# A change to a kernel

A Trainium2 kernel in raw Bass. Each change is traced through the code before it is run; then its result is given, and at the end why.

## The inputs

From the reference program:

~~~python
D_MODEL = 1024
BATCH = 1
SEQ = 1024
DEPTH = 1
CHUNK = 64
NORM_EPS = 1e-6
HG_HEADS = 4
HG_DK = 128
HG_DV = 128
HG_KEY = HG_HEADS * HG_DK
HG_VAL = HG_HEADS * HG_DV
GLA_HEADS = 4
GLA_DK = 64
GLA_DV = 128
GLA_KEY = GLA_HEADS * GLA_DK
GLA_VAL = GLA_HEADS * GLA_DV
GLA_RANK = 16
GLA_TAU = 16.0
ML_HEADS = 4
ML_DK = 64
ML_DV = 128
ML_KEY = ML_HEADS * ML_DK
ML_VAL = ML_HEADS * ML_DV
CONV_K = 4
D_MIX = HG_VAL + GLA_VAL + ML_VAL
SEGMENTS = (
    ("hg_q", HG_KEY), ("hg_f", HG_KEY), ("hg_i", HG_VAL), ("hg_z", HG_VAL),
    ("gla_q", GLA_KEY), ("gla_k", GLA_KEY), ("gla_v", GLA_VAL), ("gla_a", GLA_RANK), ("gla_z", GLA_VAL),
    ("ml_q", ML_KEY), ("ml_k", ML_KEY), ("ml_v", ML_VAL), ("ml_i", ML_HEADS), ("ml_f", ML_HEADS),
    ("ml_o", ML_VAL), ("ml_z", ML_VAL),
)
N_IN = (3 * HG_KEY + HG_VAL) - HG_KEY + HG_VAL + (2 * GLA_KEY + 2 * GLA_VAL + GLA_RANK) + (2 * ML_KEY + 3 * ML_VAL + 2 * ML_HEADS)
_first_inputs = first_inputs
RET_HEADS = 4
def setup_inputs(seed=0):
    out = dict(first_inputs(seed))
    for name, value in second_inputs(seed + 1).items():
        if name != "x":
            out[name + "_2"] = value
    for name, value in third_inputs(seed + 2).items():
        if name != "x":
            out[name + "_3"] = value
    return out
def setup_inputs(seed=0):
    import zlib
    import numpy as np
    out = dict(_drawn_inputs(seed))
    spreads = {}
    factors = {}
    for name, (base, spread) in spreads.items():
        noise = np.random.default_rng([zlib.crc32(name.encode()), seed]).standard_normal(out[name].shape)
        drawn = base * np.exp(spread * noise) if base else spread * noise
        out[name] = jnp.asarray(drawn.astype(out[name].dtype))
    for name, factor in factors.items():
        out[name] = (out[name] * factor).astype(out[name].dtype)
    return out
~~~

## The kernel

This version passes the check below. Parts that the changes do not touch are left out, as marked.

~~~python
from contextlib import ExitStack
import numpy as np
import concourse.bass as bass
from concourse import mybir
from concourse.alu_op_type import AluOpType as ALU
ACT = mybir.ActivationFunctionType
F32 = mybir.dt.float32
F32R = mybir.dt.float32r
U32 = mybir.dt.uint32
P = 128
T = 1024
D = 1024
KD = D // P
C = 128
NCH = T // C
# ... lines 16 to 19 left out
    at, out = 0, {}
# ... lines 21 to 24 left out
class Chain:
    def __init__(self, eng, sem, base=0):
        self.eng, self.sem, self.base, self.k = eng, sem, base, 0
    def __call__(self, ins):
        self.k += 1
        ins.then_inc(self.sem, 1)
        self.eng.wait_ge(self.sem, self.base + self.k)
    def ends(self, per):
        assert self.k == per, (self.k, per)
def wait_alone(eng, sem, value, passed):
    eng.wait_ge(sem, value)
    eng.sem_inc(passed, 1)
# ... lines 37 to 40 left out
def flat(ap):
    return ap.rearrange("p a t -> p (a t)")
def chunks(ap, n=NCH):
    return ap.rearrange("p (c t) -> p c t", c=n)
class Stage:
# ... lines 46 to 57 left out
    def sb(self, name, shape, dt=F32):
        return self.ctx.enter_context(self.nc.sbuf_tensor(f"{self.name}_{name}", shape, dt, side=self.side))
    def sem(self, name):
        self.sems.append(self.nc.alloc_semaphore(f"{self.name}_{name}"))
        return self.sems[-1]
# ... lines 63 to 72 left out
def pair(core, n):
    return core.ps[:, n * T:(n + 1) * T]
def project_half(pe, out, w, h, half, m=P, c0=0, nk=KD):
    t = slice(half * 512, half * 512 + 512)
    for k in range(nk):
        ins = pe.matmul(out[0:m, t], w[:, k * P + c0:k * P + c0 + m], h[:, k, t], start=(k == 0), stop=(k == nk - 1))
    return ins
def project_features(pe, out, w, h, m=P, c0=0, nk=KD):
    for half in range(2):
        ins = project_half(pe, out, w, h, half, m, c0, nk)
# ... lines 83 to 86 left out
        ins = pe.matmul(o, h[:, k, c * C:c * C + C], w[:, k * P:k * P + P],
                        start=(k == 0), stop=(k == nk - 1 and bias is None))
    if bias is not None:
        ins = pe.matmul(o, ones[0:1, :], bias, start=False, stop=True)
# ... lines 91 to 93 left out
        ins = project_chunk(pe, out, w, h, c, ones, bias, nk)
# ... lines 95 to 105 left out
    def __init__(self, core, st, name, pair_n, wt, first, places, kinds, ring=2, proj=None, before=0):
        self.proj, self.before = proj, before
        self.core, self.wt, self.first, self.places = core, wt, first, places
# ... lines 109 to 111 left out
        self.stored = [st.sem(f"{name}_stored{s}") for s in range(ring)]
        self.kept = st.sem(name + "_kept")
# ... lines 114 to 120 left out
    def load(self, sp, u):
        fixed = isinstance(u, int)
        for i in range(self.n):
            at = (u * self.n + self.first + i) * P if fixed else sp.snap(u * (self.n * P) + (self.first + i) * P)
            if not fixed or u * self.n + i >= self.ring:
                sp.wait_ge(self.done, u * self.n + (i + 1 - self.ring))
            src = self.wt[at:at + P, :] if fixed else self.wt[bass.ds(at, P), :]
            sp.dma_start(self.w[:, i % self.ring, :], src).then_inc(self.loaded[i % self.ring], 16)
    def multiply(self, pe, u, i, part=0, parts=1):
        s, (layout, _, bias) = i % self.ring, self.kinds[i]
# ... lines 131 to 159 left out
        s, (layout, func, bias) = i % self.ring, self.kinds[i]
# ... lines 161 to 165 left out
        park, first, stride = self.places[i]
        at = u * (stride * P) + first * P
        dst = park[at:at + P, :] if isinstance(u, int) else park[bass.ds(act.snap(at), P), :]
# ... lines 169 to 175 left out
def places(dram, n, first=0):
# ... lines 177 to 182 left out
        loaded = [st.sem(f"x_loaded{s}") for s in range(ring)]
        turned, kept = st.sem("turned"), st.sem("kept")
# ... lines 185 to 208 left out
def rms_norm(core, name, src, gain, dst, eps=NORM_EPS, park=None, halves=None, stream=None, loads=()):
# ... lines 210 to 281 left out
    def __init__(self, st, y, nk, ring, halves=None):
        self.y, self.nk, self.ring = y, nk, ring
        self.y_hi, self.y_lo = halves or [st.sb(n, [P, nk, T], F32R) for n in ("y_hi", "y_lo")]
        self.w = st.sb("w", [P, ring, nk * P])
        self.w_hi, self.w_lo = (st.sb(n, [P, ring, nk * P], F32R) for n in ("w_hi", "w_lo"))
        self.loaded = [st.sem(f"w_loaded{s}") for s in range(ring)]
        self.w_rounded, self.w_cut, self.y_rounded, self.y_cut, self.done, self.passed = (
            st.sem(n) for n in ("w_rounded", "w_cut", "y_rounded", "y_cut", "projected", "cut_passed"))
    def load(self, sp, wt, first, count):
        for s in range(self.ring):
            sp.dma_start(self.w[:, s, :], wt[(first + s) * P:(first + s + 1) * P, :]).then_inc(self.loaded[s], 16)
        with sp.Fori(1, count // self.ring) as i:
            for s in range(self.ring):
                self.load_next(sp, wt, first, i, s)
    def load_next(self, sp, wt, first, i, s):
        at = sp.snap(i * (self.ring * P) + (first + s) * P)
# ... lines 298 to 319 left out
    def round_y(self, act, loaded=None):
        for k in range(self.nk):
            if loaded is not None:
                act.wait_ge(loaded[k], 16)
            act.activation(self.y_hi[:, k, :], self.y[:, k % self.y.shape[1], :], ACT.Copy).then_inc(self.y_rounded, 1)
    def cut_y(self, eng):
        for k in range(self.nk):
            eng.wait_ge(self.y_rounded, k + 1)
            eng.tensor_tensor(self.y_lo[:, k, :], self.y[:, k % self.y.shape[1], :], self.y_hi[:, k, :], ALU.subtract) \
                .then_inc(self.y_cut, 1)
# ... lines 330 to 348 left out
    def __init__(self, core, st, y, nk, wt, dst, pairs=(0, 1), halves=None):
        self.wt, self.dst, self.out = wt, dst, [pair(core, n) for n in pairs]
        self.proj, self.added = SplitProjection(st, y, nk, 2, halves), st.sem("added")
    def load(self, sp):
        self.proj.load(sp, self.wt, 0, KD)
# ... lines 354 to 374 left out
    RING = 2
    def __init__(self, st, wt, y_hi, y_lo):
        self.wt, self.y_hi, self.y_lo = wt, y_hi, y_lo
        self.w = st.sb("w", [P, self.RING, D])
        self.w_hi, self.w_lo = (st.sb(n, [P, self.RING, D], F32R) for n in ("w_hi", "w_lo"))
        self.loaded = [st.sem(f"w_loaded{s}") for s in range(self.RING)]
        self.rounded, self.cut, self.done, self.passed = (st.sem(n) for n in ("w_rounded", "w_cut", "w_done", "w_passed"))
    def load(self, sp, k, u=0, per=0):
        fixed = isinstance(u, int)
        if not fixed or k >= self.RING:
            sp.wait_ge(self.cut, u * per + (k + 1 - self.RING))
        at = (u * per + k) * P if fixed else sp.snap(u * (per * P) + k * P)
        src = self.wt[at:at + P, :] if fixed else self.wt[bass.ds(at, P), :]
        sp.dma_start(self.w[:, k % self.RING, :], src).then_inc(self.loaded[k % self.RING], 16)
    def cut_tile(self, pool, k, u=0, per=0):
        s = k % self.RING
        w, hi, lo = self.w[:, s, :], self.w_hi[:, s, :], self.w_lo[:, s, :]
        if not isinstance(u, int) or k >= self.RING:
            pool.wait_ge(self.done, u * (4 * per) + 4 * (k + 1 - self.RING))
        wait_alone(pool, self.loaded[s], u * (16 * per // self.RING) + 16 * (k // self.RING + 1), self.passed)
        pool.tensor_copy(hi, w).then_inc(self.rounded, 1)
        pool.wait_ge(self.rounded, u * per + (k + 1))
        pool.tensor_tensor(lo, w, hi, ALU.subtract).then_inc(self.cut, 1)
# ... lines 398 to 406 left out
        y_hi, y_lo = halves
        for half in range(2):
# ... lines 409 to 415 left out
    def multiply_part(self, pe, out, k, part, halves, y_cut=None):
        nk = KD // 2
        for n, (half, ky, t, w, y, start, stop) in enumerate(self.passes(k % self.RING, halves, nk, part)):
# ... lines 419 to 426 left out
        for n, (part, (half, _, t, w, y, start, stop)) in enumerate(todo):
# ... lines 428 to 437 left out
        for n, (half, ky, t, w, y, start, stop) in enumerate(self.passes(k % self.RING, halves or (self.y_hi, self.y_lo))):
# ... lines 439 to 451 left out
    def __init__(self, core, st, stream, pair_n, base, before, kinds, places, ring=2):
        self.core, self.stream, self.out, self.slots = core, stream, pair(core, pair_n), 2 * ring
        self.n, self.first, self.per = len(kinds), base + before, before + len(kinds)
        self.kinds, self.places = kinds, places
        self.sb = st.sb("fill_out", [P, 2 * ring, 512])
        self.kept, self.passed = st.sem("fill_kept"), st.sem("fill_passed")
        self.stored = [st.sem(f"fill_stored{s}") for s in range(self.slots)]
# ... lines 459 to 468 left out
        i, half, s = n // 2, n % 2, n % self.slots
        (func, bias), (park, first, stride) = self.kinds[i], self.places[i]
# ... lines 471 to 475 left out
        at = act.snap(u * (stride * P) + first * P)
# ... lines 477 to 486 left out
        sg, first_other, second_other = (st.sb(n, [P, 2, T]) for n in ("sg", "rw", "sb"))
        loaded = [st.sem("loaded0"), st.sem("loaded1")]
        added, gated, g_ready, joined, back_loaded = (st.sem(n) for n in ("added", "gated", "g_ready", "joined", "back_loaded"))
# ... lines 490 to 530 left out
def out_projection(core, name, y, nk, wt, dst, halves=None):
# ... lines 532 to 554 left out
        stored = [st.sem(f"stored{s}") for s in range(ring)]
# ... lines 556 to 587 left out
        self.shifted, self.exped, self.step = st.sem("lb_shifted"), st.sem("lb_exped"), st.sem("lb_step")
# ... lines 589 to 595 left out
    def finish(self, dve):
        step = Chain(dve, self.step)
        dve.wait_ge(self.exped, 1)
        step(dve.reciprocal(self.one[:, :], self.e[:, :]))
        step(dve.tensor_tensor(self.e[:, :], self.e[:, :], self.one[:, :], ALU.mult))
        step(dve.tensor_tensor(self.lb, self.e[:, :], self.e[:, :], ALU.subtract))
        step(dve.tensor_scalar(self.om, self.lb, -1.0, 1.0, ALU.mult, ALU.add))
class Gates:
    H = 4
    def __init__(self, core, st, stream, w_a2, gl, rows_dram, room, scratch):
        self.core, self.stream, self.w_a2, self.gl, self.rows_dram = core, stream, w_a2, gl, rows_dram
        H = self.H
# ... lines 608 to 616 left out
        self.pre, self.out = pair(core, 0), [pair(core, 0), pair(core, 3)]
    def load(self, sp):
        sp.dma_start(self.wa2[64:80, :], self.w_a2).then_inc(self.a2_loaded, 16)
# ... lines 620 to 630 left out
        core, step = self.core, Chain(act, self.act_step)
# ... lines 632 to 634 left out
        step(act.activation(self.mag, self.mag, ACT.Exp, scale=-1.0))
        act.activation(self.mag, self.mag, ACT.Ln, bias=1.0).then_inc(self.softened, 1)
# ... lines 637 to 641 left out
    def finish(self, act):
        act.wait_ge(self.b_ready, 1)
        act.activation(self.eb, self.b, ACT.Exp)
        act.activation(self.m, self.m, ACT.Exp, scale=-1.0)
        act.activation(self.ke, self.ke, ACT.Exp).then_inc(self.exped, 1)
        act.wait_ge(self.exped, 1)
        for n, r in enumerate((self.b, self.ip, self.ke, self.m, self.eb)):
            act.dma_start(self.rows_dram[n * self.H:(n + 1) * self.H, :], r).then_inc(self.stored, 16)
        act.wait_ge(self.stored, 16 * 5)
    def combine(self, dve, freed):
        core, gl, H = self.core, self.gl, self.H
        step = Chain(dve, self.dve_step)
# ... lines 654 to 678 left out
        last = chunks(self.b)[:, :, C - 1:C].to_broadcast([H, NCH, C])
# ... lines 680 to 685 left out
def hg_branch(core, stream, d, gl, level_mask, fill_kinds, fill_places, parts, y, room):
    units, order = 4, ["f", "q", "v", "z"]
# ... lines 688 to 692 left out
    with Stage(core.nc, "hg") as st:
# ... lines 694 to 704 left out
        A, B = [pair(core, 0), pair(core, 1)], pair(core, 2)
# ... lines 706 to 830 left out
            def exponents(l):
                be, bo = level_views(b[:, :], l)
                ee, eo = level_views(ex[:, l % 2, :], l)
                m = 1 << l
                ref = be[:, :, m - 1:m].to_broadcast([P, T // (2 * m), m])
                dve.tensor_tensor(ee, ref, be, ALU.subtract)
                dve.tensor_tensor(eo, bo, ref, ALU.subtract).then_inc(S["expo_ready"], 1)
            def keep(n, u):
                wait_alone(dve, S["level_done"], u * (LEVELS + 1) + (n + 1), S["passed"])
                src, dst = chunks(A[n % 2]), chunks(att[:, :])
                if n == 0:
                    ins = dve.tensor_tensor(dst, src, per_chunk(core.ident[:, :]), ALU.mult)
                else:
                    ins = dve.copy_predicated(dst, bits(level_mask[:, n - 1, :]), src)
                ins.then_inc(S["att_kept"], 1)
                dve.wait_ge(S["att_kept"], u * (LEVELS + 1) + (n + 1))
# ... lines 847 to 890 left out
def gla_branch(core, stream, base, source, gl, level_mask, fill_kinds, fill_places, parts, y):
# ... lines 892 to 895 left out
    with Stage(core.nc, "gla") as st:
# ... lines 897 to 908 left out
        A, B = [pair(core, 0), pair(core, 1)], pair(core, 2)
# ... lines 910 to 1030 left out
            def exponents(l):
                be, bo = level_views(b[:, :], l)
                ee, eo = level_views(ex[:, l % 2, :], l)
                m = 1 << l
                ref = be[:, :, m - 1:m].to_broadcast([P, T // (2 * m), m])
                dve.tensor_tensor(ee, ref, be, ALU.subtract)
                dve.tensor_tensor(eo, bo, ref, ALU.subtract).then_inc(S["expo_ready"], 1)
# ... lines 1038 to 1132 left out
def mlstm_branch(core, stream, base, source, rows_dram, x_park, y, x, y_ml):
    units, nsub, H = 2, 2, 4
    PARTS = [12, 12, 10, 8, 8, 14]
# ... lines 1136 to 1138 left out
    with Stage(core.nc, "ml") as st:
# ... lines 1140 to 1155 left out
        A, B, F = [pair(core, 0), pair(core, 1)], pair(core, 2), pair(core, 3)
# ... lines 1157 to 1162 left out
            def tile(n):
                return source[n * P:(n + 1) * P, :]
# ... lines 1165 to 1203 left out
            def fill(u, part):
                for n in range(ends[part], ends[part + 1]):
                    i = u * tiles + n // 16
                    stream.multiply(pe, F, base + i, begin=n % 16 * 3, end=n % 16 * 3 + 3, free=(S["added"], 2 * i + 1),
                                    y_cut=S["y_cut"] if i == 0 else None)
# ... lines 1209 to 1447 left out
CW = 31
# ... lines 1449 to 1452 left out
    def tile(name, n):
        s = SEG2[name][0] + n * P
        return s, s + P
# ... lines 1456 to 1543 left out
def retention_branch(core, wt, d, halves):
    order = ["q0", "q1", "k0", "k1", "v0", "v1", "v2", "v3", "g0", "g1", "g2", "g3"]
    nt, units, NV = len(order), RH, RDV // P
    with Stage(core.nc, "ret") as st:
# ... lines 1548 to 1563 left out
        A, B = pair(core, 0), [pair(core, 2), pair(core, 3)]
# ... lines 1565 to 1789 left out
class GatedProjection:
# ... lines 1791 to 1797 left out
    def load(self, sp):
# ... lines 1799 to 1825 left out
    def add(self, dve, i, s, accumulate):
        out, sg = flat(self.dst[:, bass.ds(2 * i + s, 1), :]), self.sg[:, s, :]
# ... lines 1828 to 1867 left out
def conv_norm_and_projection(core, uT, gate, stage, *projection):
    with Stage(core.nc, "cnorm") as st:
        gp = GatedProjection(core, st, stage, *projection)
        mean_done, centred, squared, summed, rooted, scaled, activated, dve_step = (st.sem(n) for n in (
# ... lines 1872 to 1932 left out
def block_2(core, d):
    with Stage(core.nc, "b2") as st:
# ... lines 1935 to 1937 left out
        gate = st.sb("gate", [P, KD, T])
# ... lines 1939 to 1949 left out
SBW, SSH, RWW = 512, 16, 512
# ... lines 1951 to 1955 left out
    def tile(name, n):
        s = SEG3[name][0] + n * P
        return s, min(s + P, SEG3[name][1])
# ... lines 1959 to 1967 left out
def columns_3(i):
    cw, cb, mu = i["conv_w_3"][0], i["conv_b_3"][0], i["rw_mu_3"][0]
# ... lines 1970 to 1979 left out
def lay_out_3(i, d):
    rw, sb, ssd = (in_tiles(i["w_in_3"][0], t) for t in tile_order_3())
    y_rw, y_sb, y_ssd, o = (out_tiles(i[n][0]) for n in ("w_out_rw_3", "w_out_sb_3", "w_out_ssd_3", "w_o_3"))
# ... lines 1983 to 1992 left out
def stick_breaking_branch(core, stream, base, y, sb_park, xz_park, gate_park, y_park):
# ... lines 1994 to 1996 left out
    with Stage(core.nc, "sb") as st:
        q_loaded, k_loaded, v_loaded, y_loaded = (st.sem(n + "_loaded") for n in "qkvy")
# ... lines 1999 to 2001 left out
        neg, soft, keep, later, att = (st.sb(n, [P, 2, T]) for n in ("neg", "soft", "keep", "later", "att"))
# ... lines 2003 to 2016 left out
        def _(sp):
            def load(dst, sem, at):
                src = sb_park[at:at + P, :] if isinstance(at, int) else sb_park[bass.ds(at, P), :]
                sp.dma_start(dst, src).then_inc(sem, 16)
# ... lines 2021 to 2117 left out
        def _(dve):
# ... lines 2119 to 2121 left out
            with dve.Fori(0, units) as u:
# ... lines 2123 to 2152 left out
                yo = flat(y[:, bass.ds(u, 1), :])
                dve.tensor_tensor(yo, yo, O, ALU.mult).then_inc(S["unit_free"], 1)
                step.ends(per)
def ssd_gates(core, stream, base, rows_dram, cols, ct, btok, cb):
    H = SSH
    with Stage(core.nc, "ssdgate") as st:
        pre, bt = st.sb("pre", [P, 2, 3 + T]), st.sb("bt", [P, T])
        raw, mag, dt, cs, ec, de = (st.sb(n, [H, T]) for n in ("raw", "mag", "dt", "cs", "ec", "de"))
# ... lines 2161 to 2167 left out
        def _(sp):
# ... lines 2169 to 2171 left out
            sp.dma_start(rows_dram[0:H, :], cs[:, :]).then_inc(stored, 16)
            sp.dma_start(rows_dram[H:2 * H, :], ec[:, :]).then_inc(stored, 16)
            sp.wait_ge(stored, 32)
# ... lines 2175 to 2179 left out
        def _(pe):
# ... lines 2181 to 2188 left out
            pe.wait_ge(activated, 1)
# ... lines 2190 to 2193 left out
            pe.wait_ge(activated, 2)
# ... lines 2195 to 2201 left out
        def _(act):
            step = Chain(act, act_step)
            act.activation(a_head, core.col("a_log", 0)[0:H, :], ACT.Exp).then_inc(a_ready, 1)
            act.wait_ge(mag_ready, 1)
            step(act.activation(mag[:, :], mag[:, :], ACT.Exp, scale=-1.0))
            act.activation(mag[:, :], mag[:, :], ACT.Ln, bias=1.0).then_inc(softened, 1)
            act.wait_ge(stream.done, 4 * (base + 2))
            act.activation(pre[:, 0, 3:3 + T], pair(core, 0), ACT.Copy).then_inc(evacuated, 1)
            act.wait_ge(cs_ready, 1)
            act.activation(ec[:, :], cs[:, :], ACT.Exp)
            act.activation(de[:, :], de[:, :], ACT.Exp).then_inc(exped, 1)
            act.wait_ge(stream.done, 4 * (base + 3))
            act.activation(pre[:, 1, 3:3 + T], pair(core, 1), ACT.Copy).then_inc(evacuated, 1)
            for n, dst in enumerate((bt, ct)):
                act.wait_ge(conv_done, n + 1)
                act.activation(dst[:, :], dst[:, :], ACT.Silu, bias=core.col("ssd_cb", KD + n)).then_inc(activated, 1)
            act.wait_ge(b_turned, 1)
            act.activation(btok[:, :, :], chunks(pair(core, 2)), ACT.Copy).then_inc(b_kept, 1)
        @block.vector
        def _(dve):
            step = Chain(dve, dve_step)
            dve.wait_ge(stream.done, 4 * (base + 1))
            step(dve.tensor_scalar(raw[:, :], pair(core, 2)[0:H, :], core.col("dt_bias", 0)[0:H, :], None, ALU.add))
            dve.scalar_tensor_tensor(mag[:, :], raw[:, :], -1.0, raw[:, :], ALU.mult, ALU.max).then_inc(mag_ready, 1)
            dve.wait_ge(softened, 1)
            step(dve.scalar_tensor_tensor(dt[:, :], raw[:, :], 0.0, mag[:, :], ALU.max, ALU.add))
            dve.wait_ge(a_ready, 1)
            step(dve.tensor_scalar(raw[:, :], dt[:, :], a_head, -1.0, ALU.mult, ALU.mult))
            for c in range(NCH):
                s = slice(c * C, c * C + C)
                ins = dve.tensor_tensor_scan(cs[:, s], raw[:, s], raw[:, s], 0.0, ALU.add, ALU.bypass)
            step(ins)
            last = chunks(cs[:, :])[:, :, C - 1:C].to_broadcast([H, NCH, C])
            dve.tensor_tensor(chunks(de[:, :]), last, chunks(cs[:, :]), ALU.subtract).then_inc(cs_ready, 1)
            step(dve.memset(pre[:, :, 0:3], 0.0))
            for n, dst in enumerate((bt, ct)):
                dve.wait_ge(evacuated, n + 1)
                step(dve.tensor_scalar(dst[:, :], pre[:, n, 0:T], core.col("ssd_cw0", KD + n), None, ALU.mult))
                for j in range(1, 4):
                    ins = dve.scalar_tensor_tensor(dst[:, :], pre[:, n, j:j + T], core.col(f"ssd_cw{j}", KD + n),
                                                   dst[:, :], ALU.mult, ALU.add)
                    if j < 3:
# ... lines 2244 to 2256 stand in the diff
        xs = st.sb("xs", [P, 2, T])
        xdt, xend = st.sb("xdt", [P, NCH, P]), st.sb("xend", [P, NCH, P])
# ... lines 2259 to 2502 stand in the diff
                        ins = dve.scalar_tensor_tensor(state[r, c + 1, h], state[r, c, h],
                                                       erep[r, sub, c * C + C - 1:c * C + C],
# ... lines 2505 to 2527 stand in the diff
    r, k, v, kk, b, lw, cum, bonus = (F[:, n, :] for n in range(8))
    NL = LEVELS - 1
    with Stage(core.nc, "rw") as st:
        up, yo = st.sb("up", [P, P]), st.sb("yo", [P, T])[:, :]
        raw = st.sb("raw", [P, 1 + T])
        tok = st.sb("tok", [P, 4, NCH, P])
        at, ak = (st.sb(n, [P, T]) for n in ("at", "ak"))
        ab, ar = (st.sb(n, [P, 2, T]) for n in ("ab", "ar"))
        X, (XT, al1) = raw[:, 1:], (st.sb(n, [P, T]) for n in ("XT", "al1"))
        Y, al, tmp = v, (cum, al1), al1
        WT = st.sb("WT", [P, T])
        sa = U0 = st.sb("U0", [P, NCH, 2, 64])
        M = G = st.sb("M", [P, NCH, 64])
        gc = st.sb("gc", [P, NCH])
        S = {n: st.sem(n) for n in (
            "up_loaded", "y_stored", "evacuated", "unit_free", "raw_free", "mixed", "silu_done", "low_done", "low_kept",
            "kk_raw", "squared", "normed", "rooted", "bonus_in", "bonus_done", "cum_ready", "expd", "factors", "turned", "tok_ready",
            "prods", "prods2", "kept", "level_a", "y_done", "y_kept", "xyx", "x_ready", "w_done", "w_kept",
            "u_done", "u_kept", "sa_done", "sa_ready", "m_done", "m_ready", "out_done", "out_kept",
            "mean_done", "centred", "sq2", "var_done", "rooted2", "dve_step", "passed",
            "lo_raw", "lo_shifted", "lo_mixed", "lo_ready")}
# ... lines 2549 to 2563 left out
        def _(sp):
            def keep_y(u):
                at = sp.snap(u * P)
                sp.dma_start(y_park[bass.ds(at, P), :], yo).then_inc(S["y_stored"], 16)
# ... lines 2568 to 2570 left out
            with sp.Fori(1, units) as u:
                at = sp.snap(u * P)
                sp.wait_ge(S["low_done"], u)
                sp.dma_start(up[:, :], w_up[bass.ds(at, P), :]).then_inc(S["up_loaded"], 16)
# ... lines 2575 to 2579 left out
            sp.dma_start(y_park[(units - 1) * P:units * P, :], yo).then_inc(S["y_stored"], 16)
            sp.wait_ge(S["y_stored"], 16 * units + 16)
        @block.tensor
        def _(pe):
# ... lines 2584 to 2588 left out
            def products(dst, lhs, rhs, sub):
                for c in range(NCH):
                    ins = pe.matmul(dst[:, cs(c)], lhs[rows(sub), cs(c)], rhs[rows(sub), cs(c)], start=True, stop=True)
                return ins
# ... lines 2593 to 2787 left out
        def _(dve):
# ... lines 2789 to 2801 left out
            with dve.Fori(0, units) as u:
# ... lines 2803 to 2827 left out
                last, mid = cc[:, :, C - 1:C], cc[:, :, C // 2 - 1:C // 2]
# ... lines 2829 to 2888 left out
def block_3(core, d):
    nc = core.nc
    with Stage(nc, "b3") as st:
        with Stage(nc, "h3", side="right") as st_h:
# ... lines 2893 to 2911 left out
            cols = s2.sb("cols", [P, 3 * NCH * SSH])
            ct, btok, cb = s2.sb("ct", [P, T]), s2.sb("btok", [P, NCH, P]), s2.sb("cb", [P, 2, T])
# ... lines 2914 to 2929 left out
    def tile(name, n):
        s = SEG1[name][0] + n * P
        return [(s, s + P, 0)]
# ... lines 2933 to 2967 left out
def pack_columns(i):
    index, parts, at = {}, [], 0
    for name, vec in columns(i):
        n = -(-vec.size // P)
        col = np.zeros(n * P, np.float32)
# ... lines 2973 to 3050 left out
~~~

## The check

Each version is built for the chip and then run in the instruction-level simulator with its race detector on. The run must end, and the outputs must be finite and agree with the reference within bounds. A version can fail by a data race, a semaphore race, a deadlock, NaN or inf, wrong values, a read of memory that it has not written, or a refusal by the build. The simulator fills memory that was never written with NaN and refuses most reads of bytes that still belong to an earlier tile.

## Change 1, to the kernel above

~~~diff
--- before.py
+++ after.py
@@ -2244,13 +2244,14 @@
                         step(ins)
                 ins.then_inc(conv_done, 1)
             dve.wait_ge(turned, 1)
-            dve.tensor_copy(cols[:, :], pair(core, 3)[:, 0:3 * NCH * H])
+            dve.tensor_scalar(cols[:, 0:NCH * H], pair(core, 3)[:, 0:NCH * H], -1.0, None, ALU.mult)
+            dve.tensor_copy(cols[:, NCH * H:], pair(core, 3)[:, NCH * H:3 * NCH * H])
             for g in range(2):
                 dve.wait_ge(prod_done, g + 1)
                 dve.tensor_tensor(chunks(cb[:, g, :]), chunks(pair(core, g)),
                                   per_chunk(core.tri[:, :]), ALU.mult)
 def ssd_branch(core, stream, base, xz_park, rows_dram, cols, ct, btok, cb, y, y_park, gate_park, out_park):
-    units, per_group, H = 8, 4, SSH
+    units, H = 8, SSH
     colv = cols[:, :].rearrange("p (n c h) -> p n c h", n=3, c=NCH)
     with Stage(core.nc, "ssd") as st:
         pre = st.sb("pre", [P, 2, 3 + T])
@@ -2259,244 +2260,219 @@
         crep, erep, cdec = (st.sb(n, [P, 2, T]) for n in ("crep", "erep", "cdec"))
         att = st.sb("att", [P, 2, 2, T])
         state = st.sb("state", [P, NCH, P])
-        S = {n: st.sem(n) for n in (
-            "unit_done", "out_free", "conv_done", "activated", "expo_ready", "expd", "att_ready",
-            "x_turned", "x_ready", "update_done", "state_ready", "out_done", "z_ready", "conv_step", "expo_step", "dve_step")}
+        (pre_set, out_free, conv_done, activated, expd, att_ready, x_turned, x_ready, update_done, state_ready, out_done,
+         z_ready, unit_done, conv_step, dve_step) = (st.sem(n) for n in (
+             "pre_set", "out_free", "conv_done", "activated", "expd", "att_ready", "x_turned", "x_ready", "update_done",
+             "state_ready", "out_done", "z_ready", "unit_done", "conv_step", "dve_step"))
         y_hi, y_lo = (st.sb(n, [P, 4, T], F32R) for n in ("o_hi", "o_lo"))
-        y_rw, y_sb = y[:, 4:8, :], st.sb("y_sb", [P, 4, T])
+        raw = (y[:, 4:8, :], st.sb("y_sb", [P, 4, T]))
         sg, ev = st.sb("sg", [P, 2, T]), st.sb("ev", [P, 2, 512])
         y_loaded = [st.sem("rw_loaded"), st.sem("sb_loaded")]
-        y_rounded, y_cut, kept, gated, stored, passed = (st.sem(n) for n in (
-            "y_rounded", "y_cut", "kept", "gated", "stored", "passed"))
-        passed_act = st.sem("passed_act")
-        g_loaded = [st.sem("g_loaded0"), st.sem("g_loaded1")]
+        y_rounded, y_cut, kept, gated = (st.sem(n) for n in ("y_rounded", "y_cut", "kept", "gated"))
+        g_loaded, stored = ([st.sem(f"{n}{e}") for e in range(2)] for n in ("g_loaded", "stored"))
         c_loaded, e_loaded = st.sem("c_loaded"), st.sem("e_loaded")
-        loaded, z_loaded = [st.sem("loaded0"), st.sem("loaded1")], [st.sem("z_loaded0"), st.sem("z_loaded1")]
+        loaded, z_loaded = ([st.sem(f"{n}{par}") for par in range(2)] for n in ("loaded", "z_loaded"))
         A, F, X, U = (pair(core, n) for n in range(4))
-        def g_rows(g):
+        heads = [slice(sub * 64, sub * 64 + 64) for sub in range(2)]
+        def g_rows(u):
+            g = u // 4
             return slice(g * 64, g * 64 + 64)
-        def in_pairs(eng, unit, between=None):
-            for g in range(2):
-                if g and between is not None:
-                    between()
-                with eng.Fori(g * per_group // 2, (g + 1) * per_group // 2 - g) as two:
-                    for par in range(2):
-                        unit(g, two, par)
-            for par in range(2):
-                unit(1, units // 2 - 1, par, last=par == 1)
         block = st.block()
         @block.sync
         def _(sp):
-            def tile(n):
-                return xz_park[n * P:(n + 1) * P, :] if isinstance(n, int) else xz_park[bass.ds(sp.snap(n * P), P), :]
-            def load_pre(u, par):
-                src = tile(u * 2)
-                if not isinstance(u, int):
-                    sp.wait_ge(S["conv_done"], u - 1)
-                sp.dma_start(pre[:, par, 3:], src).then_inc(loaded[par], 16)
-            def load_z(u, par):
-                dst = y[:, u, :] if isinstance(u, int) else flat(y[:, bass.ds(u, 1), :])
-                src = tile(u * 2 + 1)
-                if not isinstance(u, int):
-                    sp.wait_ge(S["z_ready"], u - 1)
-                sp.dma_start(dst, src).then_inc(z_loaded[par], 16)
-            def load_rows(u, n, dst, sem, used, count):
-                def row(r):
-                    return rows_dram[r:r + 1, :] if isinstance(r, int) else rows_dram[bass.ds(sp.snap(r), 1), :]
-                src = [row(u * 2 + (n * H + sub)).to_broadcast([P, T]) for sub in range(2)]
-                if not isinstance(u, int) or u:
-                    sp.wait_ge(used, u * count)
+            def load_pre(u):
+                if u >= 2:
+                    sp.wait_ge(conv_done, u - 1)
+                sp.dma_start(pre[:, u % 2, 3:], xz_park[2 * u * P:(2 * u + 1) * P, :]).then_inc(loaded[u % 2], 16)
+            def load_z(u):
+                if u >= 4:
+                    sp.wait_ge(y_cut, 4)
+                if u >= 2:
+                    sp.wait_ge(z_ready, u - 1)
+                sp.dma_start(y[:, u, :], xz_park[(2 * u + 1) * P:(2 * u + 2) * P, :]).then_inc(z_loaded[u % 2], 16)
+            def load_rows(u, n, dst, sem):
                 for sub in range(2):
-                    sp.dma_start(dst[:, sub, :], src[sub]).then_inc(sem, 16)
+                    r = n * H + u * 2 + sub
+                    sp.dma_start(dst[:, sub, :], rows_dram[r:r + 1, :].to_broadcast([P, T])).then_inc(sem, 16)
             def load_c(u):
-                load_rows(u, 0, crep, c_loaded, S["expo_ready"], 2)
+                if u:
+                    sp.wait_ge(expd, 2 * u)
+                load_rows(u, 0, crep, c_loaded)
             def load_e(u):
-                load_rows(u, 1, erep, e_loaded, S["state_ready"], 1)
-            def load_gates(u):
-                for e in range(2):
-                    at = (u * 2 + e) * P
-                    src = gate_park[at:at + P, :] if isinstance(u, int) else gate_park[bass.ds(sp.snap(u * (2 * P) + e * P), P), :]
-                    sp.dma_start(sg[:, e, :], src).then_inc(g_loaded[e], 16)
-            def store_parts(u):
-                for e in range(2):
-                    at = (u * 2 + e) * P
-                    dst = out_park[at:at + P, :] if isinstance(u, int) else out_park[bass.ds(sp.snap(u * (2 * P) + e * P), P), :]
-                    sp.wait_ge(gated, u * 4 + (2 * e + 4))
-                    sp.dma_start(dst, sg[:, e, :]).then_inc(stored, 16)
-            load_pre(0, 0)
+                if u:
+                    sp.wait_ge(state_ready, u)
+                load_rows(u, 1, erep, e_loaded)
+            def load_gates(u, e):
+                if u:
+                    sp.wait_ge(stored[e], 16 * u)
+                at = (u * 2 + e) * P
+                sp.dma_start(sg[:, e, :], gate_park[at:at + P, :]).then_inc(g_loaded[e], 16)
+            def store_part(u, e):
+                at = (u * 2 + e) * P
+                sp.wait_ge(gated, 4 * u + 2 * e + 4)
+                sp.dma_start(out_park[at:at + P, :], sg[:, e, :]).then_inc(stored[e], 16)
+            load_pre(0)
             load_c(0)
-            load_pre(1, 1)
+            for k in range(4):
+                sp.dma_start(raw[0][:, k, :], y_park[k * P:(k + 1) * P, :]).then_inc(y_loaded[0], 16)
             load_e(0)
+            load_pre(1)
+            load_c(1)
+            for e in range(2):
+                load_gates(0, e)
+            for u in range(2):
+                load_z(u)
+            stream.load(sp, base + stream.RING)
             for k in range(4):
-                sp.dma_start(y_rw[:, k, :], y_park[k * P:(k + 1) * P, :]).then_inc(y_loaded[0], 16)
-            load_c(1)
-            load_gates(0)
-            for u in range(2):
-                load_z(u, u)
-            for k in range(4):
-                sp.dma_start(y_sb[:, k, :], y_park[(4 + k) * P:(5 + k) * P, :]).then_inc(y_loaded[1], 16)
-            stream.load(sp, base + stream.RING)
-            with sp.Fori(0, units // 2 - 1) as two:
-                for par in range(2):
-                    u = two * 2 + (par + 1)
-                    load_pre(u + 1, par)
-                    load_e(u)
-                    load_c(u + 1)
-                    sp.wait_ge(y_cut, 4)
-                    load_z(u + 1, par)
-                    store_parts(u - 1)
-                    sp.wait_ge(stored, u * 32)
-                    load_gates(u)
-                    stream.load(sp, base + stream.RING + 1 + par, two, 2)
-            load_e(units - 1)
-            store_parts(units - 2)
-            sp.wait_ge(stored, (units - 1) * 32)
-            load_gates(units - 1)
-            stream.load(sp, base + stream.RING + units - 1)
-            store_parts(units - 1)
-            sp.wait_ge(stored, units * 32)
+                sp.dma_start(raw[1][:, k, :], y_park[(4 + k) * P:(5 + k) * P, :]).then_inc(y_loaded[1], 16)
+            for u in range(units):
+                if u + 2 < units:
+                    load_c(u + 2)
+                    load_z(u + 2)
+                if u + 1 < units:
+                    load_e(u + 1)
+                store_part(u, 0)
+                if u + 2 < units:
+                    load_pre(u + 2)
+                if u + 1 < units:
+                    stream.load(sp, base + stream.RING + 1 + u)
+                    load_gates(u + 1, 0)
+                store_part(u, 1)
+                if u + 1 < units:
+                    load_gates(u + 1, 1)
+            for e in range(2):
+                sp.wait_ge(stored[e], 16 * units)
         @block.gpsimd
         def _(pool):
-            def cut_y(first):
-                for k in range(4):
-                    pool.wait_ge(y_rounded, first + k + 1)
-                    pool.tensor_tensor(y_lo[:, k, :], (y_sb if first else y_rw)[:, k, :], y_hi[:, k, :], ALU.subtract) \
-                        .then_inc(y_cut, 1)
-            def unit(two, par):
-                stream.cut_tile(pool, base + stream.RING - 1 + par, two, 2)
-                for e in range(2):
-                    for half in range(2):
-                        n = 4 * par + 2 * e + half
-                        t = slice(half * 512, half * 512 + 512)
-                        pool.wait_ge(kept, two * 8 + (n + 3))
-                        wait_alone(pool, g_loaded[e], two * 32 + (16 * par + 16), passed)
-                        pool.tensor_tensor(sg[:, e, t], sg[:, e, t], ev[:, half, :], ALU.mult).then_inc(gated, 1)
-            for g in range(2):
-                cut_y(4 * g)
-                with pool.Fori(2 * g, 2 * g + 2) as two:
-                    for par in range(2):
-                        unit(two, par)
+            for u in range(units):
+                if u % 4 == 0:
+                    for k in range(3):
+                        pool.wait_ge(y_rounded, u + k + 1)
+                        pool.tensor_tensor(y_lo[:, k, :], raw[u // 4][:, k, :], y_hi[:, k, :], ALU.subtract).then_inc(y_cut, 1)
+                stream.cut_tile(pool, base + stream.RING - 1 + u)
         @block.tensor
         def _(pe):
-            def turn(u, par):
-                pe.wait_ge(S["activated"], u + 1)
+            def turn(u):
+                pe.wait_ge(activated, u + 1)
                 for c in range(NCH):
                     s = slice(c * C, c * C + C)
-                    ins = pe.transpose(X[:, s], xs[:, par, s], core.ident[:, :])
-                ins.then_inc(S["x_turned"], 1)
-            def fill(two, par, begin, end):
-                stream.multiply_two(pe, F, base + par, two, 2, begin, end, (y_hi, y_lo), (kept, two * 8 + (4 * par + 1)))
-            def unit(g, two, par, last=False):
-                u = two * 2 + par
-                pe.wait_ge(S["x_ready"], u + 1)
+                    ins = pe.transpose(X[:, s], xs[:, u % 2, s], core.ident[:, :])
+                ins.then_inc(x_turned, 1)
+            def fill(u, begin, end):
+                if u % 4 == 0 and begin == 0:
+                    pe.wait_ge(y_cut, u + 4)
+                stream.multiply_two(pe, F, base + u, 0, 0, begin, end, (y_hi, y_lo), (kept, 4 * u + 1))
+            def update(u):
+                pe.wait_ge(x_ready, u + 1)
+                g = u // 4
                 for c in range(NCH - 1):
-                    ins = pe.matmul(U[g_rows(g), c * P:c * P + P], btok[:, c, g * 64:g * 64 + 64], xend[:, c, :],
+                    ins = pe.matmul(U[g_rows(u), c * P:c * P + P], btok[:, c, g * 64:g * 64 + 64], xend[:, c, :],
                                     start=True, stop=True)
-                ins.then_inc(S["update_done"], 1)
-                if par == 0:
-                    pe.wait_ge(y_cut, 4 * g + 4)
-                fill(two, par, 0, 18)
-                pe.wait_ge(S["state_ready"], u + 1)
-                pe.wait_ge(S["att_ready"], u * 2 + 2)
-                pe.wait_ge(S["out_free"], u + 1)
-                for sub in range(2):
-                    h = slice(sub * 64, sub * 64 + 64)
+                ins.then_inc(update_done, 1)
+            def products(u):
+                r = g_rows(u)
+                pe.wait_ge(state_ready, u + 1)
+                pe.wait_ge(att_ready, u * 2 + 2)
+                pe.wait_ge(out_free, u + 1)
+                for sub, h in enumerate(heads):
                     for c in range(NCH):
                         s = slice(c * C, c * C + C)
-                        ins = pe.matmul(A[h, s], xdt[:, c, h], att[:, par, sub, s], start=True, stop=(c == 0))
+                        ins = pe.matmul(A[h, s], xdt[:, c, h], att[:, u % 2, sub, s], start=True, stop=(c == 0))
                         if c:
-                            ins = pe.matmul(A[h, s], state[g_rows(g), c, h], cdec[g_rows(g), sub, s],
-                                            start=False, stop=True)
-                ins.then_inc(S["out_done"], 1)
-                fill(two, par, 18, 33)
-                if not last:
-                    turn(u + 1, 1 - par)
-                fill(two, par, 33, 48)
-            turn(0, 0)
-            in_pairs(pe, unit)
+                            ins = pe.matmul(A[h, s], state[r, c, h], cdec[r, sub, s], start=False, stop=True)
+                ins.then_inc(out_done, 1)
+            turn(0)
+            for u in range(units):
+                first = 0 if u == 0 else 16
+                fill(u, 0, first)
+                update(u)
+                fill(u, first, 48)
+                products(u)
+                if u + 1 < units:
+                    turn(u + 1)
         @block.scalar
         def _(act):
-            def silu(u, par):
-                act.wait_ge(S["conv_done"], u + 1)
-                x = xs[:, par, :]
-                act.activation(x, x, ACT.Silu, bias=core.col_at("ssd_cb", u)).then_inc(S["activated"], 1)
-            def decays(u, par):
-                for sub in range(2):
-                    act.wait_ge(S["expo_ready"], u * 2 + (sub + 1))
-                    a = att[:, par, sub, :]
-                    act.activation(a, a, ACT.Exp).then_inc(S["expd"], 1)
-            def round_y(first):
+            def silu(u):
+                act.wait_ge(conv_done, u + 1)
+                x = xs[:, u % 2, :]
+                act.activation(x, x, ACT.Silu, bias=core.col("ssd_cb", u)).then_inc(activated, 1)
+            def decays(u, sub):
+                act.wait_ge(c_loaded, 32 * u + 32)
+                if u >= 2:
+                    act.wait_ge(out_done, u - 1)
+                for c in range(NCH):
+                    s = slice(c * C, c * C + C)
+                    ins = act.activation(att[:, u % 2, sub, s], crep[:, sub, s], ACT.Exp,
+                                         bias=colv[:, 0, c, u * 2 + sub:u * 2 + sub + 1])
+                ins.then_inc(expd, 1)
+            def round_y(b):
+                act.wait_ge(y_loaded[b], 64)
                 for k in range(4):
-                    act.wait_ge(y_loaded[first // 4], 64)
-                    act.activation(y_hi[:, k, :], (y_sb if first else y_rw)[:, k, :], ACT.Copy).then_inc(y_rounded, 1)
-            def keep(two, par, n):
+                    act.activation(y_hi[:, k, :], raw[b][:, k, :], ACT.Copy).then_inc(y_rounded, 1)
+            def keep(u, n):
                 half = n % 2
-                act.wait_ge(gated, two * 8 + (4 * par + n + 1))
-                wait_alone(act, stream.done, two * 8 + (4 * (base + par) + n + 1), passed_act)
+                act.wait_ge(gated, 4 * u + n + 1)
+                act.wait_ge(stream.done, 4 * (base + u) + n + 1)
                 act.activation(ev[:, half, :], F[:, half * 512:half * 512 + 512], ACT.Copy).then_inc(kept, 1)
-            def unit(g, two, par, last=False):
-                u = two * 2 + par
-                keep(two, par, 0)
-                if not last:
-                    silu(u + 1, 1 - par)
-                keep(two, par, 1)
-                act.wait_ge(z_loaded[par], two * 16 + 16)
-                z = flat(y[:, bass.ds(u, 1), :])
-                act.activation(z, z, ACT.Silu).then_inc(S["z_ready"], 1)
-                if not last:
-                    decays(u + 1, 1 - par)
-                keep(two, par, 2)
-                keep(two, par, 3)
             act.sem_inc(kept, 2)
             act.sem_inc(gated, 2)
-            silu(0, 0)
-            decays(0, 0)
+            for sub in range(2):
+                decays(0, sub)
+            silu(0)
             round_y(0)
-            in_pairs(act, unit, between=lambda: round_y(4))
+            for u in range(units):
+                if u + 1 < units:
+                    decays(u + 1, 0)
+                keep(u, 0)
+                if u + 1 < units:
+                    decays(u + 1, 1)
+                keep(u, 1)
+                act.wait_ge(z_loaded[u % 2], 16 * (u // 2) + 16)
+                act.activation(y[:, u, :], y[:, u, :], ACT.Silu).then_inc(z_ready, 1)
+                keep(u, 2)
+                keep(u, 3)
+                if u == 3:
+                    round_y(1)
+                if u + 1 < units:
+                    silu(u + 1)
         @block.vector
         def _(dve):
-            per = 1 + 1 + (NCH - 3) + 1
-            def convolve(u, par, load):
-                x = xs[:, par, :]
-                step = Chain(dve, S["conv_step"], u * 3)
-                dve.wait_ge(loaded[par], load * 16 + 16)
-                step(dve.tensor_scalar(x, pre[:, par, 0:T], core.col_at("ssd_cw0", u), None, ALU.mult))
+            step = Chain(dve, dve_step)
+            def convolve(u):
+                x, taps = xs[:, u % 2, :], Chain(dve, conv_step, 3 * u)
+                dve.wait_ge(loaded[u % 2], 16 * (u // 2) + 16)
+                if u >= 2:
+                    dve.wait_ge(unit_done, u - 1)
+                taps(dve.tensor_scalar(x, pre[:, u % 2, 0:T], core.col("ssd_cw0", u), None, ALU.mult))
                 for j in range(1, 4):
-                    ins = dve.scalar_tensor_tensor(x, pre[:, par, j:j + T], core.col_at(f"ssd_cw{j}", u), x,
-                                                   ALU.mult, ALU.add)
+                    ins = dve.scalar_tensor_tensor(x, pre[:, u % 2, j:j + T], core.col(f"ssd_cw{j}", u), x, ALU.mult, ALU.add)
                     if j < 3:
-                        step(ins)
-                ins.then_inc(S["conv_done"], 1)
-            def spread(u, n, h, width):
-                return colv[:, n, :, bass.ds(u * 2 + h, 1)].to_broadcast([P, NCH, width])
-            def exponents(u, par):
-                dve.wait_ge(c_loaded, u * 32 + 32)
+                        taps(ins)
+                ins.then_inc(conv_done, 1)
+            def mask(u):
                 for sub in range(2):
-                    a = chunks(att[:, par, sub, :])
-                    dve.tensor_tensor(a, chunks(crep[:, sub, :]), spread(u, 0, sub, C), ALU.subtract).then_inc(S["expo_step"], 1)
-                for sub in range(2):
-                    a = chunks(att[:, par, sub, :])
-                    dve.wait_ge(S["expo_step"], u * 2 + (sub + 1))
-                    dve.tensor_scalar(a, a, 0.0, None, ALU.min).then_inc(S["expo_ready"], 1)
-            def unit(g, two, par, last=False):
-                u, r = two * 2 + par, g_rows(g)
-                step = Chain(dve, S["dve_step"], u * per)
-                heads = [slice(sub * 64, sub * 64 + 64) for sub in range(2)]
-                dve.wait_ge(S["x_turned"], u + 1)
+                    dve.wait_ge(expd, u * 2 + (sub + 1))
+                    a = att[:, u % 2, sub, :]
+                    dve.scalar_tensor_tensor(a, a, 1.0, cb[:, u // 4, :], ALU.min, ALU.mult).then_inc(att_ready, 1)
+            def spread(u, n, sub, width):
+                return colv[:, n, :, u * 2 + sub:u * 2 + sub + 1].to_broadcast([P, NCH, width])
+            def take_x(u):
+                dve.wait_ge(x_turned, u + 1)
                 for sub, h in enumerate(heads):
                     ins = dve.tensor_tensor(xdt[:, :, h], chunks(X)[:, :, h], spread(u, 1, sub, 64), ALU.mult)
                 step(ins)
                 for sub, h in enumerate(heads):
                     ins = dve.tensor_tensor(xend[:, :, h], xdt[:, :, h], spread(u, 2, sub, 64), ALU.mult)
-                ins.then_inc(S["x_ready"], 1)
+                ins.then_inc(x_ready, 1)
+            def take_out(u):
+                x = xs[:, u % 2, :]
+                dve.scalar_tensor_tensor(x, x, core.col("d_skip", u), A, ALU.mult, ALU.add).then_inc(out_free, 1)
+            def advance_state(u):
+                r = g_rows(u)
                 dve.wait_ge(e_loaded, u * 32 + 32)
                 for sub in range(2):
                     dve.tensor_tensor(cdec[r, sub, :], ct[r, :], erep[r, sub, :], ALU.mult)
-                for sub in range(2):
-                    dve.wait_ge(S["expd"], u * 2 + (sub + 1))
-                    a = att[:, par, sub, :]
-                    dve.tensor_tensor(a, a, cb[:, g, :], ALU.mult).then_inc(S["att_ready"], 1)
-                dve.wait_ge(S["update_done"], u + 1)
+                dve.wait_ge(update_done, u + 1)
                 step(dve.tensor_copy(state[r, 1, :], U[r, 0:P]))
                 for c in range(1, NCH - 1):
                     for sub, h in enumerate(heads):
@@ -2505,23 +2481,49 @@
                                                        U[r, c * P + sub * 64:c * P + sub * 64 + 64], ALU.mult, ALU.add)
                     if c < NCH - 2:
                         step(ins)
-                ins.then_inc(S["state_ready"], 1)
-                if not last:
-                    convolve(u + 1, 1 - par, two + par)
-                    exponents(u + 1, 1 - par)
-                dve.wait_ge(S["out_done"], u + 1)
-                step(dve.scalar_tensor_tensor(xs[:, par, :], xs[:, par, :], core.col_at("d_skip", u), A, ALU.mult, ALU.add))
-                dve.sem_inc(S["out_free"], 1)
-                dve.wait_ge(S["z_ready"], u + 1)
-                yo = flat(y[:, bass.ds(u, 1), :])
-                dve.tensor_tensor(yo, yo, xs[:, par, :], ALU.mult).then_inc(S["unit_done"], 1)
-                dve.wait_ge(S["unit_done"], u + 1)
-                step.ends(per)
-            dve.memset(pre[:, :, 0:3], 0.0).then_inc(S["out_free"], 1)
-            dve.wait_ge(S["out_free"], 1)
-            convolve(0, 0, 0)
-            exponents(0, 0)
-            in_pairs(dve, unit)
+                ins.then_inc(state_ready, 1)
+            def gate(u, n):
+                e, half = n // 2, n % 2
+                t = slice(half * 512, half * 512 + 512)
+                dve.wait_ge(kept, 4 * u + n + 3)
+                dve.wait_ge(g_loaded[e], 16 * u + 16)
+                dve.tensor_tensor(sg[:, e, t], sg[:, e, t], ev[:, half, :], ALU.mult).then_inc(gated, 1)
+            def finish(u):
+                dve.wait_ge(z_ready, u + 1)
+                dve.wait_ge(out_free, u + 2)
+                dve.tensor_tensor(y[:, u, :], y[:, u, :], xs[:, u % 2, :], ALU.mult).then_inc(unit_done, 1)
+            def cut_last(b):
+                dve.wait_ge(y_rounded, 4 * b + 4)
+                dve.tensor_tensor(y_lo[:, 3, :], raw[b][:, 3, :], y_hi[:, 3, :], ALU.subtract).then_inc(y_cut, 1)
+            dve.memset(pre[:, :, 0:3], 0.0).then_inc(pre_set, 1)
+            dve.sem_inc(out_free, 1)
+            dve.wait_ge(pre_set, 1)
+            convolve(0)
+            mask(0)
+            for u in range(units):
+                if u:
+                    dve.wait_ge(out_done, u)
+                take_x(u)
+                if u:
+                    take_out(u - 1)
+                advance_state(u)
+                if u == 0:
+                    cut_last(0)
+                gate(u, 0)
+                gate(u, 1)
+                if u:
+                    finish(u - 1)
+                if u + 1 < units:
+                    convolve(u + 1)
+                gate(u, 2)
+                gate(u, 3)
+                if u + 1 < units:
+                    mask(u + 1)
+                if u == 3:
+                    cut_last(1)
+            dve.wait_ge(out_done, units)
+            take_out(units - 1)
+            finish(units - 1)
 def rwkv_branch(core, stream, w_up, lo, F, y_park, gate_park, sb_park):
     order = ["r", "k", "v", "g"]
     nt, units = 4, 4
~~~

### Trace

1. Hunks in order.
 - `ssd_gates`: the `cols` copy is split. Columns 0:128 become `-pair3`, columns 128:384 stay plain (NCH*H = 128).
 - `ssd_branch` setup: semaphores become names, `stored` and `g_loaded` are lists of two, `raw` is a tuple, and `in_pairs` goes.
 - Sync: static loads, with `stored[e]` per slot.
 - gpsimd: cuts k=0..2 of each half of y, and runs `cut_tile` with static u.
 - Tensor: order is fill, update, fill, products, turn. `multiply_two` gets u=0, per=0.
 - Scalar: `decays` reads `crep` with bias from `colv` block 0.
 - Vector: `mask`, `take_x`, `take_out`, `advance_state`, `gate`, `finish`, `cut_last`.

2. `cols`. Both new writes go to disjoint columns, with PSUM as one input each and fp32 output. The old exponent was min(crep - col, 0), then exp, then times cb. The new one is exp(crep + (-col)), then `ALU.min` 1.0, then times `cb`. min(exp(x),1) equals exp(min(x,0)) if exp does not make NaN. Can exp give inf in the non-causal part? cs is a cumulative negative sum per chunk of 128 steps. With x = cs[t]-cs[s] positive for s>t, exp may reach +inf if the sum exceeds 88. min(inf,1)=1 is then finite in the mask output, but att holds inf "on the way". cs = sum of -dt*exp(a_log). The draws are not printed. If A reaches 16 and dt 0.1, the span is 128*1.6=205. Whether the simulator objects to an inf in an intermediate is not shown. The arithmetic result stays finite, since the min comes before the multiply by zero.

3. Is the bias operand legal? `colv[:, 0, c, h:h+1]` is [P,1] fp32 in SBUF. Rows: att partition is s (the cb row) and the free axis is t, so bias per chunk c is -cs at s in chunk c, head h. This matches the old spread(u,0,sub). `cols` was written in the earlier Stage. Its last writes precede the Stage end, as before.

4. Scalar `decays(u)` waits. `c_loaded` reaches 32u+32, and `out_done` u-1 frees att[u%2], last read by products(u-2). Old contents of att were read and written by `mask(u-2)`, which products(u-2) awaited through `att_ready`. crep is reloaded after `expd` 2u. The load for u+1 needs expd 2(u+1), both decays of u. Can `c_loaded` 32u+32 be met by increments from u+1? That load waits for expd of u, so no.

5. Sync order. load_c(1) waits expd 2, and decays(0) comes first on scalar and needs only load_c(0). This closes. load_z(0), load_z(1) have no waits and write y tiles 0,1, while raw[0] is y[:,4:8]. `stream.load(base+2)` waits `cut` of base, made before or by the previous branch; with RING 2, gpsimd here starts at base+1. raw[1] loads last, with no wait.
 Loop u=0: load_c(2) waits expd 4, load_z(2) waits z_ready 1, load_e(1) waits state_ready 1, store_part(0,0) waits gated 4. gated starts at 2, and gates n=0,1 bring it to 4. load_pre(2) waits conv_done 1. stream.load(base+3) waits cut of base+1. load_gates(1,0) waits stored[0] 16. store(0,1) waits gated 6.

6. Does load_c(2) deadlock at u=0? decays(1,0) and (1,1) on scalar come around keep(0,0). keep(0,0) waits gated 1 (preset 2) and stream.done 4*base+1, from PE fill(0,0,0), whose size is first=0. Then update(0) waits x_ready 1: turn(0) waits activated 1, from silu(0), after conv 0. take_x(0) follows. Then fill(0,0,48) waits y_cut 4.
 y_cut: gpsimd gives 3 after y_rounded 1..3. `cut_last(0)` gives the fourth after y_rounded 4, on vector after advance_state(0). advance_state(0) waits e_loaded 32 and update_done 1, which PE has issued before the fill. No cycle.
 What does `multiply_two` do with begin=end=0? Its body is left out. At u=0, `begin == 0` makes the y_cut wait appear in the empty call too: `if u % 4 == 0 and begin == 0: pe.wait_ge(y_cut, u + 4)` is reached by fill(0,0,0), before update(0).

7. That corrects step 6. PE order at u=0 is turn(0), fill(0,0,0) with wait y_cut >= 4, then update(0). Vector order at u=0 is convolve(0), mask(0), take_x(0), advance_state(0) and then cut_last(0). advance_state(0) waits `update_done, u + 1` = 1, signalled only by PE update(0), which stands behind the y_cut wait.
 Who else raises y_cut? gpsimd does `range(3)` at u=0, giving 3. The next group, u=4, waits y_rounded 5, from round_y(1), which scalar issues after keep(3,3). cut_last(0) is the only fourth increment and is queued behind advance_state(0). So PE waits on vector and vector waits on PE. Is there an escape in `first = 0 if u == 0 else 16`? fill(0, 0, first) calls the function regardless, with begin 0 and no guard on end. The test `u % 4 == 0 and begin == 0` is true.

8. Is gpsimd able to bypass it? y_cut starts at zero in this Stage (`st.sem`). No `sem_inc` on y_cut is printed. The cycle stands on every schedule.

9. Remaining places. u=4: fill(4,0,16) waits y_cut 8. gpsimd gives 3 more (7), and cut_last(1) at the end of u=3 on vector follows mask(4), which waits expd 10. decays(4) comes on scalar after round_y(1) and silu(4), and its wait is out_done 3. cut_last(1) waits y_rounded 8 from round_y(1), issued before u=4. No cycle there. y_hi rewriting by round_y(1) follows keep(3,3), which awaits stream.done of the whole of base+3.

10. PSUM: take_out(u-1) reads A while PE runs update into U and fill into F. X and U are separate pairs, and turn(u+1) writes X after x_ready u+1 was met in update(u). At take_x(u), xdt is rewritten after `dve.wait_ge(out_done, u)`. `cdec` and `state` sit behind the same wait. `out_free` at products(u) needs u+1: preset 1, plus take_out(u-1).

11. `load_z(u)` for u=4..7 overwrites raw[0] = y[:,4:8]. It waits `y_cut, 4`, which includes vector's cut of k=3, though y_cut 4 could not come from gpsimd alone before round_y(1). Gate order: gate(u,2) waits kept 4u+5 and g_loaded[1]. sg and ev are guarded by gated and stored.

12. Weighing. The possible inf of step 2 would be met in `decays(0, sub)`, but rests on unseen draws and does not survive the min. The certain fault is the cycle of step 7: PE at `wait y_cut >= 4`, vector at `wait update_done >= 1`, scalar at keep(0,0) waiting for stream.done, sync behind them. It needs no timing. The forecast is a hang in the first trip.

Verdict before the run: it deadlocks (chance of passing: 4 in 100).

### Result

The version produced NaN or inf.

~~~text
NonfiniteError: dt.float32@ssd_crep_set+1024:[[2048, 128], [1, 128]]_acted has 341 nonfinite elements, 2.081298828125%
~~~

## Trying a fix

The message names an activation reading `crep` from element 1024 in a [128, 128] view: `decays` with `sub` 1 and `c` 0. Of 16384 results, 341 (2.08%) are nonfinite. `ACT.Exp` takes crep - cs unclamped, and in the acausal half, where cs falls along the chunk, that is positive and passes 88. Step 2 saw this inf but trusted the later `ALU.min`; the check inspects every result. The change dropped the clamp at 0 before the exponential. The clamp must return ahead of `ACT.Exp`: Relu of cs - crep, then Exp with scale -1.0, gives exp(min(crep - cs, 0)) on the same engine. Its bias is plain cs, so the negated third of `cols` goes. The cycle of step 7 is also real, and was hidden: `fill(0, 0, 0)` waits for `y_cut` 4 before `update(0)`, so that empty call must go.

~~~diff
--- before.py
+++ after.py
@@ -2245,6 +2245,5 @@
                 ins.then_inc(conv_done, 1)
             dve.wait_ge(turned, 1)
-            dve.tensor_scalar(cols[:, 0:NCH * H], pair(core, 3)[:, 0:NCH * H], -1.0, None, ALU.mult)
-            dve.tensor_copy(cols[:, NCH * H:], pair(core, 3)[:, NCH * H:3 * NCH * H])
+            dve.tensor_copy(cols[:, :], pair(core, 3)[:, 0:3 * NCH * H])
             for g in range(2):
                 dve.wait_ge(prod_done, g + 1)
@@ -2271,5 +2270,5 @@
         y_rounded, y_cut, kept, gated = (st.sem(n) for n in ("y_rounded", "y_cut", "kept", "gated"))
         g_loaded, stored = ([st.sem(f"{n}{e}") for e in range(2)] for n in ("g_loaded", "stored"))
-        c_loaded, e_loaded = st.sem("c_loaded"), st.sem("e_loaded")
+        c_loaded, e_loaded, clamped = st.sem("c_loaded"), st.sem("e_loaded"), st.sem("clamped")
         loaded, z_loaded = ([st.sem(f"{n}{par}") for par in range(2)] for n in ("loaded", "z_loaded"))
         A, F, X, U = (pair(core, n) for n in range(4))
@@ -2385,5 +2384,6 @@
             for u in range(units):
                 first = 0 if u == 0 else 16
-                fill(u, 0, first)
+                if u:
+                    fill(u, 0, first)
                 update(u)
                 fill(u, first, 48)
@@ -2403,7 +2403,10 @@
                 for c in range(NCH):
                     s = slice(c * C, c * C + C)
-                    ins = act.activation(att[:, u % 2, sub, s], crep[:, sub, s], ACT.Exp,
+                    ins = act.activation(att[:, u % 2, sub, s], crep[:, sub, s], ACT.Relu, scale=-1.0,
                                          bias=colv[:, 0, c, u * 2 + sub:u * 2 + sub + 1])
-                ins.then_inc(expd, 1)
+                ins.then_inc(clamped, 1)
+                act.wait_ge(clamped, 2 * u + sub + 1)
+                a = att[:, u % 2, sub, :]
+                act.activation(a, a, ACT.Exp, scale=-1.0).then_inc(expd, 1)
             def round_y(b):
                 act.wait_ge(y_loaded[b], 64)
~~~

Relu gives a value of at least 0, so Exp with scale -1.0 stays within 0 and 1, and the causal part is unchanged. `clamped` orders the two passes over `att`; `expd` still frees `crep` afterwards. Without the empty fill, `update(0)` lets `advance_state(0)` reach `cut_last(0)`, which raises `y_cut` to 4. One semaphore is added. What remains is the new schedule, never run past this point, and the left-out body of `multiply_two` with its static arguments. Chance of passing: 80 in 100.

The patched version passed the check.

The run confirms the patched version in the simulator (it was not run on a chip). The patch cures the overflow. It gives up the negated third of `cols` and adds one `Exp` pass per head, with a wait; `ALU.min` 1.0 in `mask` is now redundant. No run tested the fill hunk alone. "must go" is too strong: dropping only its `y_cut` wait would do. "the check inspects every result" is unproven: the message shows one activation's output.

## Why change 1 failed

The deciding rule comes from the message: an activation result may not be nonfinite, even in the masked half. Before the change, `dve.tensor_scalar(a, a, 0.0, None, ALU.min)` ran before `ACT.Exp`, so no argument exceeded 0.

The second fault, by the printed lines, has its own rule: on one engine, a wait must not stand before an instruction of that engine on which an increment that it needs depends. The old `unit` issued the update before `pe.wait_ge(y_cut, 4 * g + 4)`, and `pool` made all four cuts.

On a chip, min(inf, 1.0) is 1 by the code's arithmetic, so the overflow alone likely harms nothing (not run). The Trainium skill's page on ScalarE activation tables mentions a high saturation result but not its value for exp.

The trace in hindsight. Step 2 had the overflow, even a span of 205, then set it aside: "Whether the simulator objects to an inf in an intermediate is not shown". The printed check lists "NaN or inf" as a failure of its own, apart from "wrong values". Step 12 repeated this with "does not survive the min". The removed clamp was printed and showed that positive arguments were expected.

The ranking was also wrong. `decays(0, 1)` waits only for `c_loaded` 32 and stands before every `keep`, so the overflow comes before a hang can be reported.

Step 6 said "No cycle", which was false and which step 7 corrected. It also took the `stream.done` count that `keep(0, 0)` awaits from `fill(0, 0, 0)`. That call covers no part of the tile, so the count has to come from `fill(0, 0, 48)`; the body of `multiply_two` is left out. The cycle of steps 7 and 8 holds by the printed lines, though no run shows it. The patched version lacks it, since `if u:` skips the empty `fill(0, 0, 0)`. A chip would likely hang there.

Step 9 misplaced `decays(4, ...)`: both calls precede `round_y(1)` and `silu(4)` on scalar, in trip u = 3.

To carry over. When a change moves a clamp from before an exponential to after it, evaluate the argument in the masked half too, because this check can stop at a nonfinite intermediate, as it did here at an activation's result. Rank such a fault by where its instruction stands relative to any hang.
